# A change to a kernel

A Trainium2 kernel in Tile for eight cores. Each change is traced through the code before it is run; then its result is given, and at the end why.

## The inputs

From the reference program:

~~~python
D_MODEL = 1024
BATCH = 1
SEQ = 1024
DEPTH = 1
CHUNK = 64
EPS = 1e-6
SSM_HEADS = 16
SSM_HEAD_DIM = 64
SSM_D_INNER = SSM_HEADS * SSM_HEAD_DIM
SSM_GROUPS = 2
SSM_STATE = 128
SSM_CONV = 4
SSM_XBC = SSM_D_INNER + 2 * SSM_GROUPS * SSM_STATE
GDN_HEADS = 8
GDN_DK = 128
GDN_DV = 128
GDN_KEY = GDN_HEADS * GDN_DK
GDN_VAL = GDN_HEADS * GDN_DV
GDN_CONV = 4
GDN_QKV = 2 * GDN_KEY + GDN_VAL
D_FF = 4 * D_MODEL
FFN_CONV = 3
PLE_DIM = 256
IN_SIZES = (SSM_D_INNER, SSM_XBC, SSM_HEADS, GDN_QKV, GDN_VAL, GDN_HEADS, GDN_HEADS, 2 * D_MODEL)
IN_SPLITS = tuple(sum(IN_SIZES[:j + 1]) for j in range(len(IN_SIZES) - 1))
D_IN = sum(IN_SIZES)
kernel_name = 'hybrid_ssd_deltanet_parallel_gated_block'
~~~

The reference program's inputs, by name, type and shape, before any split over the cores:

~~~text
x: bfloat16 [1, 1024, 1024]
p: bfloat16 [1, 1, 1024, 256]
g_mix_pre: bfloat16 [1, 1024]
w_in: bfloat16 [1, 1024, 8736]
conv_ssm_w: bfloat16 [1, 4, 1536]
conv_ssm_b: bfloat16 [1, 1536]
ssm_dt_bias: bfloat16 [1, 16]
ssm_a_log: bfloat16 [1, 16]
ssm_d: bfloat16 [1, 16]
ssm_norm_g: bfloat16 [1, 1024]
conv_gdn_w: bfloat16 [1, 4, 3072]
gdn_dt_bias: bfloat16 [1, 8]
gdn_a_log: bfloat16 [1, 8]
gdn_norm_g: bfloat16 [1, 128]
w_br_ssm: bfloat16 [1, 1024, 1024]
w_br_gdn: bfloat16 [1, 1024, 1024]
w_out: bfloat16 [1, 1024, 1024]
g_mix_post: bfloat16 [1, 1024]
g_ffn_pre: bfloat16 [1, 1024]
w_ffn_gate: bfloat16 [1, 1024, 4096]
w_ffn_up: bfloat16 [1, 1024, 4096]
conv_ffn_w: bfloat16 [1, 3, 4096]
conv_ffn_b: bfloat16 [1, 4096]
w_ffn_down: bfloat16 [1, 4096, 1024]
g_ffn_post: bfloat16 [1, 1024]
w_ple_gate: bfloat16 [1, 1024, 1024]
w_ple_proj: bfloat16 [1, 256, 1024]
g_ple_post: bfloat16 [1, 1024]
~~~

## The kernel

This version passes the check below. Parts that the changes do not touch are left out, as marked.

~~~python
import contextlib
import numpy as np
import ml_dtypes
import concourse.bass as bass
from concourse import mybir
from concourse.libnrt import PhysicalAddress
from concourse.replica_groups import get_dma_mask_from_physical, logical_to_physical_core_id
from concourse.kernels.custom_comms.mesh import (
    tile_mesh_allgather_device,
    tile_mesh_alltoall_device,
)
F = mybir.ActivationFunctionType
ALU = mybir.AluOpType
BF = mybir.dt.bfloat16
F32 = mybir.dt.float32
G8 = [list(range(8))]
P = 128
S = 1024
D = 1024
HW = 130
EPS = 1e-6
NEG = -1e30
SILU = "silu_and_others"
LNEXP = "natural_log_exp_and_others"
GELU = "gelu_apprx_tanh_and_others"
TANH = "exp_and_others"
SIGM = "sigmoid_and_others"
def input_shard_spec():
    ax = ("core_a", "core_b", "hbm")
    return {"x": (None, ax, None), "p": (None, None, ax, None)}
def _consts():
# ... lines 32 to 47 left out
    return np.concatenate(mats, axis=1).astype(ml_dtypes.bfloat16)
def _bc(ap, n, axis):
    shape = list(ap.shape)
    a = ap.unsqueeze(axis)
    shape.insert(axis, n)
    return a.to_broadcast(shape)
def kernel(tc, ins, outs):
# ... lines 55 to 62 left out
    ACT = mybir.EngineType.Activation
    DVE = mybir.EngineType.DVE
    NOSYNC = mybir.DependencyInfo(mybir.DependencyClass.NoSync, mybir.DependencyReason.DATA)
# ... lines 66 to 73 left out
    def size(shape, dt):
        n = 2 if dt == BF else 4
        for s in shape[1:]:
            n *= s
        return (n + 31) // 32 * 32
    def at(name, shape, dt, off):
        return big.tile(shape, dt, name=name, offset=off)
    class Region:
        def __init__(self, start):
            self.o = start
        def __call__(self, name, shape, dt):
            o = self.o
            self.o += size(shape, dt)
            return at(name, shape, dt, o)
    NB = {"pj": 2, "m": 3, "f": 3}
    def bank(tag="m", shape=None, dt=F32):
        return ps.tile(shape or [P, 512], dt, name=f"ps_{tag}", tag=tag, bufs=NB[tag])
    v, s_, t_, g_ = nc.vector, nc.scalar, nc.tensor, nc.gpsimd
    def after(insts, target, reason):
        for x in insts if isinstance(insts, list) else [insts]:
            tc.add_manual_dep(
                x.ins, target.ins.name,
                mybir.DependencyInfo(mybir.DependencyClass.Sync, mybir.DependencyReason.DATA),
                reason=reason,
            )
    rp = Region(0)
    cst = rp("cst", [P, 13 * 128 + 48], BF)
    ident = cst[:, 0:128]
    ones = cst[:, 128:256]
    ucum = cst[:, 256:384]
    negi = cst[:, 384:512]
# ... lines 105 to 118 left out
    flagt = rp("flagt", [P, 2], F32)
# ... lines 120 to 127 left out
    xT = rp("xT", [P, 8, HW], BF)
# ... lines 129 to 146 left out
    wsm = rp("wsm", [P, 8, 4], BF)
# ... lines 148 to 157 left out
    def tiles(r, dct):
        return [r(n, sh, BF) for n, sh in dct]
    CH = [P, 8, 128]
# ... lines 161 to 191 left out
    BT, CT = tiles(rd, [("BT", [P, S]), ("CT", [P, S])])
    Brow, xdt = tiles(rd, [(n, CH) for n in ("Brow", "xdt")])
    Mh = [at(f"Mh{i}", CH, BF, c_off + 2048 + 2048 * i) for i in range(2)]
    prev = at("prev", CH, BF, c_off)
    xdd = at("xdd", CH, BF, c_off + 6144)
    rd.o += 8192
# ... lines 198 to 218 left out
    warm = at("warm", [P, 512], BF, c_off + 8192)
    mine = [at(f"mine{i}", [P, 512], BF, d_off + 1024 * i) for i in range(2)]
    xn = at("xn", [P, 1024], BF, d_off + 2048)
    re = Region(d_off + 24576)
    mga = re("mga", [P, 8, HW], F32)
    mgb = re("mgb", [P, 8, HW], F32)
    mixT = re("mixT", [P, 8, HW], BF)
    h2 = re("h2", [P, 8, HW], BF)
    x1 = re("x1", [P, 8, HW], BF)
    tmo = re("tmo", [P, 8, HW], BF)
    x1r = re("x1r", [P, 1024], BF)
    pprg = re("pprg", [P, 1024], F32)
# ... lines 231 to 238 left out
    assert re.o <= 212800, re.o
    def wload(nm, off, cnt, dst=None):
        dst = Wt[nm][:] if dst is None else dst
        return nc.sync.dma_start(out=dst, in_=w_in[:, bass.ds(off, cnt)].rearrange("(k p) f -> p k f", p=128))
    s_.dma_start(out=xrow[:], in_=x_d[:, :])
    nc.sync.dma_start(out=cst[:, 0:128], in_=cdram[:, 0:128])
    g_.dma_start(out=prg[:], in_=ins["g_mix_pre"][0, :].rearrange("(r c) -> r c", c=128))
    nc.sync.dma_start(out=cst[:, 128:], in_=cdram[:, 128:])
    pid = nc.sync.partition_id()
# ... lines 248 to 253 left out
    v.memset(warm[:], 1.0)
    def keep_warm(rhs, n):
        pw_ = bank("pj")
        for _ in range(n):
            t_.matmul(pw_[:], warm[:, 0:128], rhs, start=True, stop=True)
    keep_warm(warm[:], 10)
    v.memset(epst[:], EPS)
    v.memset(ones1[:], 1.0)
# ... lines 262 to 265 left out
    s_.preload_act_table_set(LNEXP)
    cg = ins["conv_gdn_w"][0]
    cs = ins["conv_ssm_w"][0]
    cb = ins["conv_ssm_b"]
    wload("k", offs["k"], 128)
    wload(None, pid + 6672, 1, wsm[:, :, 0:1])
    wload(None, pid + 6680, 1, wsm[:, :, 1:2])
    wload(None, pid * 2 + 2560, 2, wsm[:, :, 2:4])
    nc.sync.dma_start(out=prA[24:25, :], in_=cb[0:1, bass.ds(pid * 128, 128)])
    nc.sync.dma_start(out=prA[25:26, :], in_=cb[0:1, bass.ds(grp * 128 + 1024, 128)])
    nc.sync.dma_start(out=prA[26:27, :], in_=cb[0:1, bass.ds(grp * 128 + 1280, 128)])
    nc.sync.dma_start(out=prA[27:28, :], in_=ins["gdn_norm_g"][0:1, :])
    nc.sync.dma_start(out=scal[:, 0:2], in_=ins["ssm_dt_bias"][0, bass.ds(pid * 2, 2)].partition_broadcast(P))
    nc.sync.dma_start(out=scal[:, 2:4], in_=ins["ssm_a_log"][0, bass.ds(pid * 2, 2)].partition_broadcast(P))
    nc.sync.dma_start(out=scal[:, 6:7], in_=ins["gdn_dt_bias"][0, bass.ds(pid, 1)].partition_broadcast(P))
    nc.sync.dma_start(out=scal[:, 7:8], in_=ins["gdn_a_log"][0, bass.ds(pid, 1)].partition_broadcast(P))
    nc.sync.dma_start(out=scal[:, 4:6], in_=ins["ssm_d"][0, bass.ds(pid * 2, 2)].partition_broadcast(P))
    for a, o in ((1, 1024), (0, 0), (2, 2048)):
        g_.dma_start(out=prA[4 * a:4 * a + 4, :], in_=cg[:, bass.ds(gpid * 128 + o, 128)])
    g_.dma_start(out=prA[12:16, :], in_=cs[:, bass.ds(gpid * 128, 128)])
    g_.dma_start(out=prA[16:20, :], in_=cs[:, bass.ds(ggrp * 128 + 1024, 128)])
    g_.dma_start(out=prA[20:24, :], in_=cs[:, bass.ds(ggrp * 128 + 1280, 128)])
    qload = wload("q", offs["q"], 128)
    late = []
    late.append(wload("v", offs["v"], 128))
    for nm in ("xs", "B", "C", "z", "gate", "mg0", "mg1"):
        late.append(wload(nm, offs[nm], 128))
    late.append(nc.sync.dma_start(out=flagt[:], in_=flag_d[bass.ds(pid, 1), :].to_broadcast([P, 2])))
    r8 = lambda nme: ins[nme][0, :].rearrange("(r c) -> r c", c=128)
    for o, nme, n in ((0, "g_mix_post", 8), (8, "g_ffn_pre", 8), (16, "g_ffn_post", 8), (24, "ssm_norm_g", 8), (32, "conv_ffn_b", 32)):
        late.append(nc.sync.dma_start(out=prB[o:o + n, :], in_=r8(nme)))
    late.append(nc.sync.dma_start(out=pr2[:], in_=ins["conv_ffn_w"][0].rearrange("t (r c) -> (t r) c", c=128)))
    late.append(nc.sync.dma_start(out=prow[:], in_=ins["p"][0, 0, :, :]))
    for dst, nme in ((wbs, "w_br_ssm"), (wbg, "w_br_gdn")):
        late.append(nc.sync.dma_start(out=dst[:], in_=ins[nme][0].rearrange("(k p) f -> p k f", p=128)))
    C = {}
    co = [0]
    def col(name, n):
        o = co[0]
        co[0] += n
        C[name] = cols[:, o:o + n]
        return C[name]
    def rsq(dst, src, scale):
        s_.activation(dst, src, F.Ln, scale=scale, bias=epst[:])
        s_.activation(dst, dst, F.Exp, scale=-0.5)
    man = contextlib.ExitStack()
    man.enter_context(tc.manual_schedule(engines={ACT}))
    ss = col("ss", 3)
    rs = col("rs", 1)
    s_.activation(xn[:, 0:512], xrow[:, 0:512], F.Square, accum_out=ss[:, 0:1])
    v.scalar_tensor_tensor(xn[:, 512:1024], xrow[:, 512:1024], 1.0, xrow[:, 512:1024], ALU.mult, ALU.mult, accum_out=ss[:, 1:2])
    v.tensor_tensor(ss[:, 2:3], ss[:, 0:1], ss[:, 1:2], ALU.add)
    rsq(rs, ss[:, 2:3], 1.0 / D)
    v.tensor_scalar(dgx[:, 0, :], ident, rs, None, ALU.mult)
    dgi = v.scalar_tensor_tensor(dgx[:, 1, :], ident, rs, dgx[:, 0, :], ALU.mult, ALU.subtract)
    pg_ = bank("m", [P, 8], BF)
    t_.transpose(pg_[:], prg[:], ident[0:8, 0:8])
    gc_ = v.tensor_copy(gT[:], pg_[:])
    tc.add_manual_dep(gc_.ins, dgi.ins.name, NOSYNC, reason="chain first")
    gather = es.enter_context(contextlib.ExitStack())
    cc = gather.enter_context(tc.collective(replica_groups=G8, shared_outs=[h[:] for h in hT], sems=2))
    incs = []
    for i in range(2):
        pt = bank("f", [P, 4, 128], F32)
        for k in range(4):
            kk = i * 4 + k
            for d in range(2):
                t_.matmul(pt[:, k, :], xrow[:, kk * 128:(kk + 1) * 128], dgx[:, d, :], start=k == 0 and d == 0, stop=d == 1, skip_group_check=True)
        m3 = mine[i][:].rearrange("p (k t) -> p k t", k=4)
        if i == 0:
            v.tensor_tensor(m3, pt[:], _bc(gT[:, 0:4], 128, 2), ALU.mult)
        else:
            for k in range(4):
                lastev = s_.activation(m3[:, k, :], pt[:, k, :], F.Copy, scale=gT[:, 4 + k:5 + k])
        incs.append(cc.remote_dma_broadcast_einops(hT[i][:], mine[i][:], remote_sem=cc.sems[i], repeat="R p f -> S p R f"))
    after(qload, lastev, "gather first")
    keep_warm(mine[0][:], 14)
    for i in range(2):
        cc.wait_inc(cc.sems[i], incs[i], acquire=[hT[i][:]])
    gather.close()
    hk = [hT[k // 4][:].rearrange("p r (k t) -> p r k t", k=4)[:, :, k % 4, :] for k in range(8)]
    v.tensor_copy(uf[:], ucum)
    v.memset(onesf[:], 1.0)
    pt = bank("f", [P, 8, 128], BF)
    for k in range(8):
        ti = t_.transpose(pt[:, k, :], xrow[:, k * 128:(k + 1) * 128], ident)
        if k == 0:
            after(ti, lastev, "gather first")
    v.tensor_copy(xT[:, :, 2:HW], pt[:])
    def prc(i):
        return pTA[:, i:i + 1]
    def proj(nm, hf, evac, tag="pj"):
        pt = bank(tag, [P, 4, 128], F32)
        for k in range(8):
            i = t_.matmul(pt[:], Wt[nm][:, k, :], hk[k][:, hf * 4:(hf + 1) * 4, :], start=k == 0, stop=k == 7)
        if evac is None:
            return pt[:].rearrange("p r t -> p (r t)")
        evac(pt[:].rearrange("p r t -> p (r t)"), hf)
        return i
    def pad_ev(pad):
        def ev(pt, hf):
            s_.copy(pad[:, 3 + hf * 512:3 + (hf + 1) * 512], pt)
        return ev
    def conv_v(pad, acc, wbase, lo=0, n=1024):
        a = acc[:, lo:lo + n]
        i = v.tensor_scalar(a, pad[:, lo:lo + n], prc(wbase), None, ALU.mult)
        for j in range(1, 4):
            v.scalar_tensor_tensor(a, pad[:, lo + j:lo + j + n], prc(wbase + j), a, ALU.mult, ALU.add)
        return i
    def c8(g2):
        return slice(g2 * 4, g2 * 4 + 4)
    def tl(c):
        return slice(c * 128, (c + 1) * 128)
    def h3(a, g2):
        return a[:, g2 * 512:(g2 + 1) * 512].rearrange("p (c f) -> p c f", c=4)
    def vrow(dst, hl, src):
        h0, h1 = (hl[:, d, :].rearrange("p (c f) -> p c f", f=3) for d in range(2))
        v.tensor_copy(h0, src)
        v.tensor_tensor(h1, src, h0, ALU.subtract)
        pt = bank("m", [48, 128], BF)
        t_.transpose(pt[:], hl[:].rearrange("p a b -> p (a b)"), ident)
        return v.tensor_copy(dst[0:48, :], pt[:])
    def rowa(vt, f, g2, raw, tag):
        pt = bank(tag, [P, 4, 128], F32)
        for c in range(4):
            j = (g2 * 4 + c) * 3 + f
            t_.matmul(pt[:, c, :], sel[:, j:j + 1].to_broadcast([P, 128]), vt[:], start=c == 0, stop=raw is not None, skip_group_check=True)
        if raw is not None:
            s_.activation(raw[:, c8(g2), :], pt[:], F.Exp)
        return pt
    def rowm(pt, g2, mask, dst, vt, fb):
        t_.matmul(pt[:], ident, _bc(mask, 4, 1), start=False, stop=False, skip_group_check=True)
        t_.matmul(pt[:], vt[:], _bc(nsel[:, c8(g2), fb], 128, 2), start=False, stop=True, skip_group_check=True)
        s_.activation(dst[:, c8(g2), :], pt[:], F.Exp)
    pks = [bank("pj", [P, 4, 128], F32) for _ in range(2)]
    for kh in range(2):
        for hf in range(2):
            for k in range(kh * 4, kh * 4 + 4):
                last_ = t_.matmul(pks[hf][:], Wt["k"][:, k, :], hk[k][:, hf * 4:(hf + 1) * 4, :], start=k == 0, stop=k == 7)
            if kh == 1:
                pad_ev(pads[0])(pks[hf][:].rearrange("p r t -> p (r t)"), hf)
                if hf == 0:
                    first = last_
    after(late, first, "bulk loads behind the gather")
    pp = bank("f", [P, 28], BF)
    t_.transpose(pp[:], prA[:], ident[0:28, 0:28])
    v.tensor_copy(pTA[:], pp[:])
    for j in list(range(12, 16)) + list(range(4, 12)):
        g_.tensor_scalar(dg[:, j, :], ident, prc(12 + j if j < 12 else j - 12), None, ALU.mult)
    conv_v(pads[0], accs[0], 4, 0, 512)
    pcol = bank("f", [P, 8, 4], F32)
    for t in range(8):
        for k in range(8):
            t_.matmul(pcol[:, t, :], hk[k][:, t, :], wsm[:, k, :], start=k == 0, stop=k == 7)
    x4 = col("x4", 32).rearrange("p (c f) -> p c f", f=4)
    dtb = col("dtb", 3)
    v.tensor_copy(dtb[:, 0:1], scal[:, 6:7])
    v.tensor_copy(dtb[:, 1:3], scal[:, 0:2])
    v.tensor_scalar(x4[:, :, 0:1], pcol[:, :, 0:1], -1.0, None, ALU.mult)
    v.tensor_tensor(x4[:, :, 1:4], pcol[:, :, 1:4], _bc(dtb, 8, 1), ALU.add)
    ax = col("ax", 32).rearrange("p (c f) -> p c f", f=4)
    v.scalar_tensor_tensor(ax[:], x4[:], -1.0, x4[:], ALU.mult, ALU.min)
    conv_v(pads[0], accs[0], 4, 512, 512)
    coef = col("coef", 3)
    s_.activation(coef[:, 0:1], scal[:, 7:8], F.Exp)
    s_.activation(coef[:, 1:3], scal[:, 2:4], F.Exp)
    v.tensor_scalar(coef[:], coef[:], -1.0, None, ALU.mult)
    proj("q", 0, pad_ev(pads[1]))
    s_.activation(ax[:], ax[:], F.Exp)
    s_.activation(ax[:], ax[:], F.Ln, bias=ones1[:])
    proj("q", 1, pad_ev(pads[1]))
    sp = col("sp", 32).rearrange("p (c f) -> p c f", f=4)
    v.scalar_tensor_tensor(sp[:], x4[:], 0.0, ax[:], ALU.max, ALU.add)
    vals = col("vals", 24).rearrange("p (c f) -> p c f", f=3)
    v.tensor_tensor(vals[:], sp[:, :, 1:4], _bc(coef, 8, 1), ALU.mult)
    pcum = bank("f", [P, 48], F32)
    vflat = vals.rearrange("p c f -> p (c f)")
    t_.matmul(pcum[:, 0:24], uf[:], vflat, start=True, stop=True)
    t_.matmul(pcum[:, 24:48], onesf[:], vflat, start=True, stop=True)
    cum = col("cum", 24).rearrange("p (c f) -> p c f", f=3)
    last = col("last", 24).rearrange("p (c f) -> p c f", f=3)
# ... lines 447 to 454 left out
        pt = bank("f")
# ... lines 456 to 472 left out
    gc = cum[:, :, 0]
    V = col("V", 24).rearrange("p (c f) -> p c f", f=3)
    t1 = col("t1", 8)
    lnb = col("lnb", 8)
    v.tensor_scalar(lnb[:], sp[:, :, 0], -1.0, None, ALU.mult)
    v.tensor_tensor(t1[:], gc, lnb[:], ALU.add)
    v.tensor_tensor(V[:, :, 0], t1[:], lnrk, ALU.add)
    v.scalar_tensor_tensor(V[:, :, 1], lnrq, -0.5 * float(np.log(128.0)), gc, ALU.add, ALU.add)
    v.tensor_tensor(V[:, :, 2], gc, lnrk, ALU.subtract)
    vlast = vrow(vtg, vhl2, V[:])
    ex = col("ex", 8 * 7)
    b8 = lambda i, n=1: ex[:, 8 * i:8 * (i + n)]
    v.tensor_copy(b8(0), lnb[:])
    v.tensor_copy(b8(1), V[:, :, 0])
    v.tensor_tensor(b8(2), last[:, :, 0], V[:, :, 2], ALU.subtract)
    v.tensor_copy(ex[:, 24:40].rearrange("p (c f) -> p c f", f=2), last[:, :, 1:3])
    v.tensor_tensor(ex[:, 40:56].rearrange("p (c f) -> p c f", f=2), last[:, :, 1:3], cum[:, :, 1:3], ALU.subtract)
    dl = col("dl", 8)
    exo = col("exo", 56)
    units = [(vts, 1 + h, g2, Ea[h], Lh[h], 1 + h) for h in range(2) for g2 in range(2)]
    units += [(vtg, 1, g2, Eq, E2, 2) for g2 in range(2)]
    live = {}
    def unit(i):
        vt, f, g2, raw, dst, fb = units[i]
        live[i] = rowa(vt, f, g2, raw, "f")
    def unit_end(i):
        vt, f, g2, raw, dst, fb = units[i]
        rowm(live[i], g2, negi, dst, vt, fb)
    conv_v(pads[2], accs[1], 8, 0, 512)
    pq_ = []
    for i, nm in enumerate(("B", "C")):
        pt = bank("pj", [P, 260], F32)
        for k in range(8):
            t_.matmul(pt[:, 4:260].rearrange("p (r t) -> p r t", r=2), Wt[nm][:, k, :], hk[k][:, bass.ds(tq * 2, 2), :], start=k == 0, stop=k == 7, skip_group_check=True)
            t_.matmul(pt[:, 1:4].unsqueeze(1), Wt[nm][:, k, :], hk[k][:, bass.ds((tq * 2 + 7) % 8, 1), 125:128], start=False, stop=k == 7, skip_group_check=True)
        s_.copy(padq[:, i, 1:260], pt[:, 1:260])
        v.tensor_scalar(padq[:, i, 1:4], padq[:, i, 1:4], flagt[:, 1:2], None, ALU.mult)
    pts = [rowa(vtg, 0, g2, None, "m") for g2 in range(2)]
    for g2 in range(2):
        rowm(pts[g2], g2, negs, E1, vtg, 2)
    s_.activation(exo[:], ex[:], F.Exp)
    s_.activation(dl[:], last[:, :, 0], F.Exp)
    for c in range(8):
        g_.tensor_scalar(dgl[:, c, :], ident, dl[:, c:c + 1], None, ALU.mult)
    beta = exo[:, 0:8]
    kbes = exo[:, 8:16]
    kds = exo[:, 16:24]
    decl = exo[:, 24:40].rearrange("p (c f) -> p c f", f=2)
    v.tensor_scalar(kbes, kbes, -1.0, None, ALU.mult)
    dts = sp[:, :, 2:4]
    xds = col("xds", 16).rearrange("p (c f) -> p c f", f=2)
    v.tensor_tensor(xds[:], dts, exo[:, 40:56].rearrange("p (c f) -> p c f", f=2), ALU.mult)
    for g2 in range(2):
        pt = bank("m", [P, 4, 128], F32)
        for c in range(4):
            t_.matmul(pt[:, c, :], kT[:, tl(g2 * 4 + c)], kT[:, tl(g2 * 4 + c)], start=True, stop=True)
        v.tensor_tensor(TT[:, c8(g2), :], pt[:], E1[:, c8(g2), :], ALU.mult)
        v.tensor_tensor(TT[:, c8(g2), :], TT[:, c8(g2), :], _bc(ident, 4, 1), ALU.add)
    for g2 in range(2):
        pt = bank("m", [P, 4, 128], F32)
        for c in range(4):
            t_.matmul(pt[:, c, :], TT[:, g2 * 4 + c, :], ident, start=True, stop=True)
        v.tensor_tensor(X[:, c8(g2), :], pt[:], _bc(dmask[0], 4, 1), ALU.mult)
        v.tensor_tensor(XT[:, c8(g2), :], TT[:, c8(g2), :], _bc(dmask1t, 4, 1), ALU.mult)
    def qk_stage(g2):
        pt = bank("f", [P, 4, 128], F32)
        for c in range(4):
            t_.matmul(pt[:, c, :], kT[:, tl(g2 * 4 + c)], qT[:, tl(g2 * 4 + c)], start=True, stop=True)
        v.tensor_tensor(qkT[:, c8(g2), :], pt[:], E2[:, c8(g2), :], ALU.mult)
        g_.tensor_tensor(qdT[:, c8(g2), :], h3(qT, g2), Eq[:, c8(g2), :], ALU.mult)
    def krows(g2):
        pk = bank("f", [P, 4, 128], BF)
        for c in range(4):
            t_.transpose(pk[:, c, :], kT[:, tl(g2 * 4 + c)], ident)
        s_.copy(krow[:, c8(g2), :], pk[:])
        bsl = lambda a: _bc(a[:, c8(g2)], 128, 2)
        g_.tensor_tensor(vk[:, c8(g2), 128:256], krow[:, c8(g2), :], bsl(kbes), ALU.mult)
        g_.tensor_tensor(kd[:, c8(g2), :], krow[:, c8(g2), :], bsl(kds), ALU.mult)
    def rows_stage(g2):
        pv = bank("f", [P, 4, 128], BF)
        for c in range(4):
            t_.transpose(pv[:, c, :], vT[:, tl(g2 * 4 + c)], ident)
        v.tensor_tensor(vk[:, c8(g2), 0:128], pv[:], _bc(beta[:, c8(g2)], 128, 2), ALU.mult)
    def level(lv, fill=None):
        for g2 in range(2):
            pt = bank("m", [P, 4, 128], F32)
            for c in range(4):
                t_.matmul(pt[:, c, :], TT[:, g2 * 4 + c, :], X[:, g2 * 4 + c, :], start=True, stop=True)
            v.tensor_tensor(Fm[:, c8(g2), :], pt[:], _bc(dmask[lv], 4, 1), ALU.mult)
        done = fill() if fill else None
        for g2 in range(2):
            if lv < 6:
                px = bank("m", [P, 4, 128], F32)
                for c in range(4):
                    t_.matmul(px[:, c, :], XT[:, g2 * 4 + c, :], Fm[:, g2 * 4 + c, :], start=True, stop=True)
                s_.copy(X[:, c8(g2), :], px[:])
            px2 = bank("pj", [P, 4, 128], F32)
            for c in range(4):
                t_.matmul(px2[:, c, :], Fm[:, g2 * 4 + c, :], XT[:, g2 * 4 + c, :], start=True, stop=True)
            if g2 == 0:
                s_.copy(XT[:, c8(g2), :], px2[:])
            else:
                v.tensor_copy(XT[:, c8(g2), :], px2[:])
        if done:
            done()
    def silu_ev(dst):
        def ev(pt, hf):
            s_.activation(dst[:, hf * 512:(hf + 1) * 512], pt, F.Silu)
        return ev
    for f in (unit, unit_end):
# ... lines 583 to 585 left out
    tc.add_manual_dep(cv.ins, vlast.ins.name, NOSYNC, reason="chain first")
    v4 = lambda a: a.rearrange("p c (h f) -> p c h f", h=2)
    def ssm_rows(g2):
        px = bank("f", [P, 4, 128], BF)
        pb = bank("f", [P, 4, 128], BF)
        for c in range(4):
            t_.transpose(px[:, c, :], xsT[:, tl(g2 * 4 + c)], ident)
        for c in range(4):
            t_.transpose(pb[:, c, :], BT[:, tl(g2 * 4 + c)], ident)
        s_.copy(Brow[:, c8(g2), :], pb[:])
        s_.copy(xsr[:, c8(g2), :], px[:])
        (g_, v)[g2].tensor_tensor(v4(xdd[:, c8(g2), :]), v4(xsr[:, c8(g2), :]), _bc(xds[:, c8(g2), :], 64, 3), ALU.mult)
    def ssm_cb(g2):
        pt = bank("f", [P, 4, 128], F32)
        for c in range(4):
            t_.matmul(pt[:, c, :], BT[:, tl(g2 * 4 + c)], CT[:, tl(g2 * 4 + c)], start=True, stop=True)
        s_.copy(cbs[:, c8(g2), :], pt[:])
    def ssm_state(g2):
        pst = bank("f", [P, 4, 128], F32)
        n = 4 - g2
        for c in range(n):
            t_.matmul(pst[:, c, :], Brow[:, g2 * 4 + c, :], xdd[:, g2 * 4 + c, :], start=True, stop=True)
        s_.copy(pse[:, g2 * 4:g2 * 4 + n, :], pst[:, 0:n, :])
        for c in range(n):
            cc_ = g2 * 4 + c
            for h in range(2):
                hs = slice(64 * h, 64 * h + 64)
                v.scalar_tensor_tensor(prev[:, cc_ + 1, hs], prev[:, cc_, hs], decl[:, cc_, h:h + 1], pse[:, cc_, hs], ALU.mult, ALU.add)
    def xs_fill(hf):
        def go():
            pt = proj("xs", hf, None, "f")
            return lambda: pad_ev(pads[0])(pt, hf)
        return go
# ... lines 619 to 623 left out
    for i in range(2):
        pt = bank("f")
        for j in range(4):
            t_.matmul(pt[:, 0:256], dg[:, 4 + 4 * i + j, :], padq[:, i, 1 + j:257 + j], start=j == 0, stop=j == 3)
        s_.activation(bcs[:, 256 * i:256 * i + 256], pt[:, 0:256], F.Silu, bias=prc(25 + i))
    v.tensor_copy(bcs[:, 512:528].rearrange("p (k t) -> p k t", k=8), xT[:, :, 128:130])
    tile_mesh_allgather_device(tc, bcr[:], bcs[:], "R p f -> S p R f", replica_groups=G8)
    level(2, xs_fill(1))
    krows(0)
    krows(1)
    for hf in range(2):
        s_.activation(vT[:, hf * 512:hf * 512 + 512], accs[1][:, hf * 512:hf * 512 + 512], F.Silu)
    qk_stage(0)
    qk_stage(1)
    for i, dst in enumerate((CT, BT)):
        g_.tensor_copy(dst[:].rearrange("p (r t) -> p r t", r=4), bcr[:, bass.ds(ggrp * 4, 4), 256 * (1 - i):256 * (1 - i) + 256])
    g_.tensor_copy(xT[:, :, 0:2].unsqueeze(1), bcr[:, bass.ds((gpid + 7) % 8, 1), 512:528].rearrange("p r (k t) -> p r k t", k=8))
    def silu_fill(nm, hf, dst):
        def go():
            pt = proj(nm, hf, None, "f")
            return lambda: silu_ev(dst)(pt, hf)
        return go
    level(3, silu_fill("gate", 0, gs))
    for hf in range(2):
        conv_v(pads[0], accs[0], 12, hf * 512, 512)
    level(4, silu_fill("gate", 1, gs))
    rows_stage(0)
    rows_stage(1)
    for hf in range(2):
        s_.activation(xsT[:, hf * 512:(hf + 1) * 512], accs[0][:, hf * 512:(hf + 1) * 512], F.Silu, bias=prc(24))
    level(5, silu_fill("z", 0, zs))
    for i in range(4):
        h, g2 = i // 2, i % 2
        g_.tensor_tensor(Ch[h][:, c8(g2), :], h3(CT, g2), Ea[h][:, c8(g2), :], ALU.mult)
    level(6, silu_fill("z", 1, zs))
    g_.memset(prev[:, 0, :], 0.0)
    for g4 in range(4):
        pu = bank("m", [P, 2, 256], F32)
        for c in range(2):
            cc = g4 * 2 + c
            t_.matmul(pu[:, c, :], XT[:, cc, :], vk[:, cc, :], start=True, stop=True)
        if g4 % 2 == 0:
            s_.copy(uw[:, g4 * 2:g4 * 2 + 2, :], pu[:])
        else:
            v.tensor_copy(uw[:, g4 * 2:g4 * 2 + 2, :], pu[:])
    for g2 in range(2):
        pm = bank("m", [P, 4, 128], F32)
        pw = bank("m", [P, 4, 128], F32)
        for c in range(4):
            cc = g2 * 4 + c
            t_.matmul(pm[:, c, :], uw[:, cc, 128:256], kd[:, cc, :], start=c == 0, stop=False, skip_group_check=True)
            t_.matmul(pw[:, c, :], uw[:, cc, 128:256], qkT[:, cc, :], start=True, stop=True)
        t_.matmul(pm[:], ident, dgl[:, c8(g2), :], start=False, stop=True, skip_group_check=True)
        s_.copy(MT[:, c8(g2), :], pm[:])
        v.tensor_tensor(Qe[:, c8(g2), :], qdT[:, c8(g2), :], pw[:], ALU.add)
    pots = []
    for cc in range(8):
        if cc < 7:
            psc = bank("m", [P, 128], F32)
            t_.matmul(psc[:], kd[:, cc, :], uw[:, cc, 0:128], start=True, stop=cc == 0)
            if cc > 0:
                t_.matmul(psc[:], MT[:, cc, :], St[:, cc, :], start=False, stop=True)
            v.tensor_copy(St[:, cc + 1, :], psc[:])
        if cc % 4 == 0:
            pot = bank("m", [P, 4, 128], F32)
            pots.append(pot)
        t_.matmul(pot[:, cc % 4, :], uw[:, cc, 0:128], qkT[:, cc, :], start=True, stop=cc == 0)
        if cc > 0:
            t_.matmul(pot[:, cc % 4, :], St[:, cc, :], Qe[:, cc, :], start=False, stop=True)
    for g2 in range(2):
        ssm_rows(g2)
    for g2 in range(2):
        g_.tensor_tensor(v4(xdt[:, c8(g2), :]), v4(xsr[:, c8(g2), :]), _bc(dts[:, c8(g2), :], 64, 3), ALU.mult)
    for g2 in range(2):
        ssm_cb(g2)
        for h in range(2):
            v.tensor_tensor(Mh[h][:, c8(g2), :], cbs[:, c8(g2), :], Lh[h][:, c8(g2), :], ALU.mult)
    ssm_state(0)
    ssm_state(1)
    s_.preload_act_table_set(LNEXP)
    g_.memset(sendy[:, 0, 0:2], 0.0)
    g_.memset(sendg[:, 0, 0:2], 0.0)
    sm = sendm[:].rearrange("p c (a f) -> p c a f", a=2)
    g_.memset(sm[:, 0, :, 0:2], 0.0)
    def mg_ev(i):
        def ev(pt, hf):
            s_.copy(sm[:, c8(hf), i, 2:HW], pt.rearrange("p (c f) -> p c f", c=4))
        return ev
    opss = []
    def onorm_a(g2):
        s_.activation(osq[g2][:], pots[g2][:], F.Square)
        pss = bank("m")
        t_.matmul(pss[:], ones, osq[g2][:], start=True, stop=True)
        opss.append(pss)
    def onorm_b(g2):
        pss = opss[g2]
        s_.activation(orl[g2][:], pss[:], F.Ln, scale=1.0 / 128, bias=epst[:])
        s_.activation(orl[g2][:], orl[g2][:], F.Exp, scale=-0.5)
        v.tensor_tensor(osg[g2][:].rearrange("p (c f) -> p c f", c=4), pots[g2][:], h3(gs, g2), ALU.mult)
        v.scalar_tensor_tensor(sendg[:, c8(g2), 2:HW], osg[g2][:].rearrange("p (c f) -> p c f", c=4), prc(27), orl[g2][:].rearrange("p (c f) -> p c f", c=4), ALU.mult, ALU.mult)
    v.tensor_scalar(dD[:, 0:64], ident[:, 0:64], scal[:, 4:5], None, ALU.mult)
    v.tensor_scalar(dD[:, 64:128], ident[:, 64:128], scal[:, 5:6], None, ALU.mult)
    onorm_a(0)
    onorm_b(0)
# ... lines 728 to 735 left out
    for g2 in range(2):
        py = bank("f", [P, 4, 128], F32)
        t_.matmul(py[:], dD[:], xsT[:, g2 * 512:(g2 + 1) * 512], start=True, stop=False, skip_group_check=True)
        for c in range(4):
            cc = g2 * 4 + c
            for h in range(2):
                hs = slice(64 * h, 64 * h + 64)
                t_.matmul(py[hs, c, :], xdt[:, cc, hs], Mh[h][:, cc, :], start=False, stop=cc == 0, skip_group_check=True)
                if cc > 0:
                    t_.matmul(py[hs, c, :], prev[:, cc, hs], Ch[h][:, cc, :], start=False, stop=True, skip_group_check=True)
        v.tensor_tensor(sendy[:, c8(g2), 2:HW], py[:], h3(zs, g2), ALU.mult)
    v.tensor_copy(sendy[:, 1:8, 0:2], sendy[:, 0:7, 128:130])
    with tc.collective(replica_groups=G8, shared_outs=[recvg[:], recvy[:], recvm[:]], sems=3) as cc:
        incs = []
        for i, (dst, src) in enumerate(((recvg, sendg), (recvy, sendy), (recvm, sendm))):
            incs.append(cc.remote_dma_broadcast_einops(dst[:], src[:], remote_sem=cc.sems[i], rearrange="R P S F -> S P R F"))
        touch = g_.tensor_copy(scr[:, 0:1], sm[:, 7, 1, 2:3])
        for i, dst in enumerate((recvg, recvy, recvm)):
            cc.wait_inc(cc.sems[i], incs[i], acquire=[dst[:]])
    nc.sync.dma_start(out=wo[:], in_=ins["w_out"][0].rearrange("(k p) f -> p k f", p=128))
    slots = [c_off, g_off, d_off, wb_off, a_off]
    gw = []
# ... lines 758 to 764 left out
    def load_group(g):
        wg, wu, wd = gw[g]
        cs_ = slice(g * 512, (g + 1) * 512)
        return [
            nc.sync.dma_start(out=wg[:], in_=ins["w_ffn_gate"][0][:, cs_].rearrange("(k p) f -> p k f", p=128)),
            nc.sync.dma_start(out=wu[:], in_=ins["w_ffn_up"][0][:, cs_].rearrange("(k p) f -> p k f", p=128)),
            nc.sync.dma_start(out=wd[:], in_=ins["w_ffn_down"][0][cs_, :].rearrange("(k p) f -> p k f", p=128)),
        ]
    load_group(0)
    nc.sync.dma_start(out=gple[:], in_=ins["g_ple_post"][0, :].partition_broadcast(P))
    nc.sync.dma_start(out=wpp[:], in_=ins["w_ple_proj"][0].rearrange("(k p) f -> p k f", p=128))
    g1l = load_group(1)
    late = [nc.sync.dma_start(out=wpg[:], in_=ins["w_ple_gate"][0].rearrange("(k p) f -> p k f", p=128))]
    late += load_group(2)
    after(late, touch, "bulk loads behind the exchange")
    load_group(3)
    pp = bank("m", [P, 64], BF)
    t_.transpose(pp[:], prB[:], ident[0:64, 0:64])
    v.tensor_copy(pTB[:], pp[:])
    pp = bank("m", [P, 96], BF)
    t_.transpose(pp[:], pr2[:], ident[0:96, 0:96])
    v.tensor_copy(cwT[:], pp[:])
    pp = bank("m", [P, 2, 128], BF)
    for k in range(2):
        t_.transpose(pp[:, k, :], prow[:, k * 128:(k + 1) * 128], ident)
    v.tensor_copy(pT[:], pp[:])
    H = [slice(0, 512), slice(512, 1024)]
    def prb(i):
        return pTB[:, i:i + 1]
    alt = [0]
    def bk(shape=None, dt=F32):
        alt[0] += 1
        return bank("mf"[alt[0] % 2], shape, dt)
# ... lines 798 to 800 left out
    def tmm(w, rhs, post, between=None):
        for m0 in range(0, 8, 3):
            mm = min(3, 8 - m0)
            pt = bk([P, 3, HW])
            for mi in range(mm):
                for k in range(8):
                    t_.matmul(pt[:, mi, :], w[:, k, (m0 + mi) * 128:(m0 + mi + 1) * 128], rhs[:, k, :], start=k == 0, stop=k == 7)
            if between and m0 == 0:
                between()
            post(pt, m0, mm)
    def post_g(pt, m0, mm):
        v.scalar_tensor_tensor(mga[:, m0:m0 + mm, :], rm[:, m0:m0 + mm, 1, :], 1.0, pt[:, 0:mm, :], ALU.add, ALU.mult)
    def post_s(pt, m0, mm):
        v.scalar_tensor_tensor(mgb[:, m0:m0 + mm, :], rm[:, m0:m0 + mm, 0, :], 1.0, pt[:, 0:mm, :], ALU.add, ALU.mult)
        v.tensor_tensor(mixT[:, m0:m0 + mm, :], mgb[:, m0:m0 + mm, :], mga[:, m0:m0 + mm, :], ALU.add)
    def post_o(pt, m0, mm):
        s_.activation(sqb[:, m0:m0 + mm, :], pt[:, 0:mm, :], F.Square)
        v.tensor_tensor(mga[:, m0:m0 + mm, :], pt[:, 0:mm, :], _bc(pTB[:, m0:m0 + mm], HW, 2), ALU.mult)
    def gstat():
        rgt = stat[:, 0:2 * HW].rearrange("p (a f) -> p a f", a=2)
# ... lines 821 to 827 left out
            s_.activation(rm[:, :, a, :], rm[:, :, a, :], F.Tanh, scale=0.5)
        s_.preload_act_table_set(LNEXP)
        for k in range(8):
            v.scalar_tensor_tensor(ysn[:, k, :], recvy[:, k, :], prb(24 + k), rgt[:, k // 4, :], ALU.mult, ALU.mult)
    tmm(wbg, recvg, post_g, gstat)
    tmm(wbs, ysn, post_s)
    tmm(wo, mixT, post_o)
    def norm_rows(dst, n, sc=1.0):
        pn_ = bank("pj", [P, HW])
        for k in range(8):
            t_.matmul(pn_[:, 0:n], ones, sqb[:, k, 0:n], start=k == 0, stop=k == 7)
        rsq(dst, pn_[:, 0:n], sc / D)
    rsf = stat[:, 0:8]
    rs1 = stat[:, 2 * HW:3 * HW]
    rs2 = stat[:, 3 * HW:4 * HW]
    def norm_rows(dst, sc):
        pn_ = bank("pj", [P, HW])
        for k in range(8):
            t_.matmul(pn_[:], ones, sqb[:, k, :], start=k == 0, stop=k == 7)
        rsq(dst, pn_[:], sc)
    load_group(4)
    norm_rows(rs1, 0.25 / D)
    pqs = [bk() for _ in range(2)]
    for hf in range(2):
        for k in range(2):
            t_.matmul(pqs[hf][:], pT[:, k, :], wpp[:, k, H[hf]], start=k == 0, stop=k == 1)
        s_.copy(ppr[:, H[hf]], pqs[hf][:])
    for eng, a, b in ((v, 0, 3), (g_, 6, 8), (v, 3, 6)):
        hs = slice(a, b)
        eng.tensor_tensor(tmo[:, hs, :], mga[:, hs, :], _bc(rs1, b - a, 1), ALU.mult)
        eng.tensor_tensor(x1[:, hs, :], tmo[:, hs, :], xT[:, hs, :], ALU.add)
        s_.activation(sqb[:, hs, :], x1[:, hs, :], F.Square)
    norm_rows(rs2, 1.0 / D)
    s_.preload_act_table_set(GELU)
    pls = [bk() for _ in range(2)]
    for ks in ((0, 1, 2), (6, 7), (3, 4, 5)):
        for hf in range(2):
            for k in ks:
                t_.matmul(pls[hf][:], x1[:, k, 2:HW], wpg[:, k, H[hf]], start=k == 0, stop=k == 5)
    for k in range(8):
        xg = v.tensor_scalar(mga[:, k, :], x1[:, k, :], prb(8 + k), None, ALU.mult)
    for hf in range(2):
        pprg_i = v.scalar_tensor_tensor(pprg[:, H[hf]], pqs[hf][:], 32.0, gple[:, H[hf]], ALU.mult, ALU.mult)
        tc.add_manual_dep(pprg_i.ins, xg.ins.name, NOSYNC, reason="chain first")
    for hf in range(2):
        hs = slice(4 * hf, 4 * hf + 4)
        v.tensor_tensor(h2[:, hs, :], mga[:, hs, :], _bc(rs2, 4, 1), ALU.mult)
        v.tensor_scalar(h2[:, hs, 0:2], h2[:, hs, 0:2], flagt[:, 0:1], None, ALU.mult)
    for hf in range(2):
        s_.copy(lgx[:, H[hf]], pls[hf][:])
    g_.memset(nhalf[:], -0.5)
    cts = [mga[:, i, 0:128] for i in range(4)]
    gls = [ysn[:, i, 0:128] for i in range(4)]
    acts = [mixT[:, i, 0:128] for i in range(8)]
    pd = [bank("pj", [P, 4, 128], F32) for _ in range(2)]
    pend = []
    def down(j, act):
        wd = gw[j // 4][2]
        for m in range(8):
            t_.matmul(pd[m // 4][:, m % 4, :], wd[:, j % 4, m * 128:(m + 1) * 128], act, start=(j == 0 and m % 4 == 0), stop=j == 31, skip_group_check=True)
    glu = []
    def act_part(j, pu):
        ct, gl, act = cts[j % 4], gls[j % 4], acts[j % 8]
        s_.activation(gl, ct, F.Gelu_apprx_tanh)
        v.tensor_tensor(act, pu[:], gl, ALU.mult)
        pend.append((j, act))
        if len(pend) > (3 if j < 26 else 4):
            down(*pend.pop(0))
    for j in range(32):
        if j % 4 == 0 and 0 < j < 16:
            load_group(4 + j // 4)
        if j == 12:
            pt = bank("f", [P, 8, 128], BF)
            for k in range(8):
                t_.transpose(pt[:, k, :], x1[:, k, 2:HW], ident)
            s_.copy(x1r[:], pt[:].rearrange("p a b -> p (a b)"))
        wg, wu, wd = gw[j // 4]
        jc = slice((j % 4) * 128, (j % 4 + 1) * 128)
        pg = bank("m", [P, HW], F32)
        for k in range(8):
            t_.matmul(pg[:], wg[:, k, jc], h2[:, k, :], start=k == 0, stop=k == 7)
        pu = bank("f", [P, 128], F32)
        for k in range(8):
            t_.matmul(pu[:], wu[:, k, jc], h2[:, k, 2:HW], start=k == 0, stop=k == 7)
        ct = cts[j % 4]
        cw = lambda tap: cwT[:, tap * 32 + j:tap * 32 + j + 1]
        s_.activation(ct, pg[:, 2:HW], F.Identity, scale=cw(2), bias=prb(32 + j))
        v.scalar_tensor_tensor(ct, pg[:, 1:HW - 1], cw(1), ct, ALU.mult, ALU.add)
        v.scalar_tensor_tensor(ct, pg[:, 0:HW - 2], cw(0), ct, ALU.mult, ALU.add)
        glu.append((j, pu))
        if len(glu) > 1:
# ... lines 919 to 922 left out
    with tc.manual_schedule(engines={DVE}):
        s_.preload_act_table_set(SIGM)
        f3 = lambda hf: slice(4 * hf, 4 * hf + 4)
        for hf in range(2):
            s_.activation(sqb[:, f3(1 - hf), 0:128], pd[1 - hf][:], F.Square)
            for a, b in ((0, 2), (2, 4)):
                v.tensor_tensor(fgT[:, 4 * hf + a:4 * hf + b, :], pd[hf][:, a:b, :], _bc(pTB[:, 16 + 4 * hf + a:16 + 4 * hf + b], 128, 2), ALU.mult)
        Q = [slice(0, 512), slice(512, 768), slice(768, 1024)]
        pqs = [bk([P, q.stop - q.start]) for q in Q]
        pn_ = bk([P, 8])
        px = bk([P, 8, 128], BF)
        def fmm(j, ks):
            for k in ks:
                t_.matmul(pqs[j][:], fgT[:, k, :], wpg[:, k, Q[j]], start=k == 0, stop=k == 7)
# ... lines 937 to 942 left out
        for k in range(8):
            t_.transpose(px[:, k, :], fgT[:, k, :], ident)
        pxf = px[:].rearrange("p a b -> p (a b)")
        sqf = sqb[:].rearrange("p a b -> p (a b)")
        def logit(j):
            q = Q[j]
            v.scalar_tensor_tensor(lgs[:, q], pqs[j][:], rsf[:, 1:2], lgx[:, q], ALU.mult, ALU.add)
            s_.activation(sg[:, q], lgs[:, q], F.Sigmoid)
        def erow(j):
            q = Q[j]
            v.tensor_tensor(er[:, q], sg[:, q], ppr[:, q], ALU.mult)
            s_.activation(sqf[:, q], er[:, q], F.Square, accum_out=rsf[:, 2 + j:3 + j])
        W = [slice(256 * i, 256 * i + 256) for i in range(4)]
        def x2row(q):
            v.scalar_tensor_tensor(x2r[:, q], pxf[:, q], rsf[:, 1:2], x1r[:, q], ALU.mult, ALU.add)
        def egrow(eng, j):
            q = Q[j]
            eng.tensor_tensor(eg[:, q], sg[:, q], pprg[:, q], ALU.mult)
        v.tensor_scalar(rsf[:, 0:1], pn_[:, 0:1], 1.0 / D, EPS, ALU.mult, ALU.add)
        g_.tensor_tensor(rsf[:, 1:2], rsf[:, 0:1], nhalf[:], ALU.pow)
        logit(0)
        logit(1)
# ... lines 965 to 968 left out
        x2row(slice(0, 256))
        egrow(g_, 0)
        egrow(g_, 1)
        v.tensor_scalar(rsf[:, 5:6], rsf[:, 2:3], rsf[:, 3:4], D * EPS, ALU.add, ALU.add)
        v.tensor_tensor(rsf[:, 6:7], rsf[:, 5:6], rsf[:, 4:5], ALU.add)
        egrow(v, 2)
        x2row(slice(256, 1024))
        g_.tensor_tensor(rsf[:, 7:8], rsf[:, 6:7], nhalf[:], ALU.pow)
        fos, evs = [], []
        for i, hs in enumerate(W):
            w = hs.stop - hs.start
            fos.append(at(f"fo{i}", [P, w], BF, slots[0] + hs.start * 2))
            evs.append(at(f"ev{i}", [P, 8, w], BF, slots[0] + 2048 + hs.start * 16))
            g_.memset(evs[i][:], 0.0)
            v.scalar_tensor_tensor(fos[i][:], eg[:, hs], rsf[:, 7:8], x2r[:, hs], ALU.mult, ALU.add)
    man.close()
    with tc.collective(replica_groups=G8, shared_outs=[e[:] for e in evs], sems=4) as cc:
        for arm in tc.SwitchCoreId([mybir.EngineType.Pool]):
            r = arm.logical % 8
            roots = [logical_to_physical_core_id(arm.logical - r + q, arm.node_id_4) for q in range(8)]
            root = PhysicalAddress.from_phys(roots[0], node_id=arm.node_id_4)
            mask = get_dma_mask_from_physical(arm.pa.phys, root.phys)
            for i in range(4):
                cc.remote_dma(evs[i][:, r, :], fos[i][:], remote_sem=cc.sems[i], pid=root.pnc, routing_id=root.rid, dma_engine_mask=mask)
            if r == 0:
                total = sum(get_dma_mask_from_physical(q, root.phys).bit_count() for q in roots)
                for i in range(4):
                    cc.wait_inc(cc.sems[i], total, acquire=[evs[i][:]])
    for i, hs in enumerate(W):
        nc.sync.dma_start(out=out[0].rearrange("(r p) f -> p r f", p=128)[:, :, hs], in_=evs[i][:])
    es.close()
~~~

## The check

Each version is built for the chip and then run in the instruction-level simulator with its race detector on. The run must end, and the outputs must be finite and agree with the reference within bounds. A version can fail by a data race, a semaphore race, a deadlock, NaN or inf, wrong values, a read of memory that it has not written, or a refusal by the build. The simulator fills memory that was never written with NaN and refuses most reads of bytes that still belong to an earlier tile. Tile gives a tile its slot at its first write; tiles of one tag take their slots in the order in which the code first writes them, while other ready work may be reordered; a deadlock over slots is found when the kernel is built.

## Change 1, to the kernel above

~~~diff
--- before.py
+++ after.py
@@ -339,7 +339,7 @@
                 lastev = s_.activation(m3[:, k, :], pt[:, k, :], F.Copy, scale=gT[:, 4 + k:5 + k])
         incs.append(cc.remote_dma_broadcast_einops(hT[i][:], mine[i][:], remote_sem=cc.sems[i], repeat="R p f -> S p R f"))
     after(qload, lastev, "gather first")
-    keep_warm(mine[0][:], 14)
+    keep_warm(mine[0][:], 12)
     for i in range(2):
         cc.wait_inc(cc.sems[i], incs[i], acquire=[hT[i][:]])
     gather.close()
@@ -394,10 +394,14 @@
             s_.activation(raw[:, c8(g2), :], pt[:], F.Exp)
         return pt
     def rowm(pt, g2, mask, dst, vt, fb):
-        t_.matmul(pt[:], ident, _bc(mask, 4, 1), start=False, stop=False, skip_group_check=True)
+        if mask is not None:
+            t_.matmul(pt[:], ident, _bc(mask, 4, 1), start=False, stop=False, skip_group_check=True)
         t_.matmul(pt[:], vt[:], _bc(nsel[:, c8(g2), fb], 128, 2), start=False, stop=True, skip_group_check=True)
         s_.activation(dst[:, c8(g2), :], pt[:], F.Exp)
+        if mask is None:
+            g_.affine_select(out=dst[:, c8(g2), :], in_=dst[:, c8(g2), :], pattern=[[0, 4], [1, 128]], compare_op=ALU.is_ge, fill=0.0, base=0, channel_multiplier=-1)
     pks = [bank("pj", [P, 4, 128], F32) for _ in range(2)]
+    pcol = bank("f", [P, 8, 4], F32)
     for kh in range(2):
         for hf in range(2):
             for k in range(kh * 4, kh * 4 + 4):
@@ -406,6 +410,9 @@
                 pad_ev(pads[0])(pks[hf][:].rearrange("p r t -> p (r t)"), hf)
                 if hf == 0:
                     first = last_
+        for k in range(kh * 4, kh * 4 + 4):
+            for t in range(8):
+                t_.matmul(pcol[:, t, :], hk[k][:, t, :], wsm[:, k, :], start=k == 0 and t == 0, stop=k == 7, skip_group_check=True)
     after(late, first, "bulk loads behind the gather")
     pp = bank("f", [P, 28], BF)
     t_.transpose(pp[:], prA[:], ident[0:28, 0:28])
@@ -413,10 +420,6 @@
     for j in list(range(12, 16)) + list(range(4, 12)):
         g_.tensor_scalar(dg[:, j, :], ident, prc(12 + j if j < 12 else j - 12), None, ALU.mult)
     conv_v(pads[0], accs[0], 4, 0, 512)
-    pcol = bank("f", [P, 8, 4], F32)
-    for t in range(8):
-        for k in range(8):
-            t_.matmul(pcol[:, t, :], hk[k][:, t, :], wsm[:, k, :], start=k == 0, stop=k == 7)
     x4 = col("x4", 32).rearrange("p (c f) -> p c f", f=4)
     dtb = col("dtb", 3)
     v.tensor_copy(dtb[:, 0:1], scal[:, 6:7])
@@ -497,7 +500,7 @@
         live[i] = rowa(vt, f, g2, raw, "f")
     def unit_end(i):
         vt, f, g2, raw, dst, fb = units[i]
-        rowm(live[i], g2, negi, dst, vt, fb)
+        rowm(live[i], g2, None, dst, vt, fb)
     conv_v(pads[2], accs[1], 8, 0, 512)
     pq_ = []
     for i, nm in enumerate(("B", "C")):
@@ -852,10 +855,15 @@
         for k in range(2):
             t_.matmul(pqs[hf][:], pT[:, k, :], wpp[:, k, H[hf]], start=k == 0, stop=k == 1)
         s_.copy(ppr[:, H[hf]], pqs[hf][:])
+    chain = None
     for eng, a, b in ((v, 0, 3), (g_, 6, 8), (v, 3, 6)):
         hs = slice(a, b)
-        eng.tensor_tensor(tmo[:, hs, :], mga[:, hs, :], _bc(rs1, b - a, 1), ALU.mult)
-        eng.tensor_tensor(x1[:, hs, :], tmo[:, hs, :], xT[:, hs, :], ALU.add)
+        ti = eng.tensor_tensor(tmo[:, hs, :], mga[:, hs, :], _bc(rs1, b - a, 1), ALU.mult)
+        if a == 3:
+            tc.add_manual_dep(ti.ins, chain.ins.name, NOSYNC, reason="chain first")
+        xi = eng.tensor_tensor(x1[:, hs, :], tmo[:, hs, :], xT[:, hs, :], ALU.add)
+        if a == 0:
+            chain = xi
         s_.activation(sqb[:, hs, :], x1[:, hs, :], F.Square)
     norm_rows(rs2, 1.0 / D)
     s_.preload_act_table_set(GELU)
@@ -866,13 +874,13 @@
                 t_.matmul(pls[hf][:], x1[:, k, 2:HW], wpg[:, k, H[hf]], start=k == 0, stop=k == 5)
     for k in range(8):
         xg = v.tensor_scalar(mga[:, k, :], x1[:, k, :], prb(8 + k), None, ALU.mult)
+    v.tensor_scalar(mga[:, :, 0:2], mga[:, :, 0:2], flagt[:, 0:1], None, ALU.mult)
     for hf in range(2):
         pprg_i = v.scalar_tensor_tensor(pprg[:, H[hf]], pqs[hf][:], 32.0, gple[:, H[hf]], ALU.mult, ALU.mult)
         tc.add_manual_dep(pprg_i.ins, xg.ins.name, NOSYNC, reason="chain first")
     for hf in range(2):
         hs = slice(4 * hf, 4 * hf + 4)
         v.tensor_tensor(h2[:, hs, :], mga[:, hs, :], _bc(rs2, 4, 1), ALU.mult)
-        v.tensor_scalar(h2[:, hs, 0:2], h2[:, hs, 0:2], flagt[:, 0:1], None, ALU.mult)
     for hf in range(2):
         s_.copy(lgx[:, H[hf]], pls[hf][:])
     g_.memset(nhalf[:], -0.5)
~~~

### Trace

1. The diff, hunk by hunk:
 - `keep_warm(mine[0][:], 12)`: two fewer dummy matmuls into one `pj` bank.
 - `rowm`: the mask matmul becomes optional. With None, an in-place `g_.affine_select` on `dst[:, c8(g2), :]` follows the Exp.
 - `pcol` (tag `f`, [P,8,4] F32) is created before the `pks` loop. Its 64 matmuls are split over `kh`, with k outside and t inside and a new start rule, and the old block is removed.
 - `unit_end` passes None, which touches `Lh[0]`, `Lh[1]` and `E2`.
 - The `x1` loop gains a NoSync edge from the third trip's first op to the first trip's add.
 - The flag multiply moves from `h2[:, hs, 0:2]` to `mga[:, :, 0:2]`.

2. `keep_warm`: does anyone read `pw_`? No line does. Every matmul has `start=True, stop=True` on one tile, so 12 or 14 leave the same state. No semaphore count depends on it.

3. `pcol` accumulation. Do eight groups in one bank wipe each other's bits? First trip, kh=0, k=0, t=0: `start=k == 0 and t == 0` is True, so the bank's bits are cleared and columns 0..3 are written. At k=0, t=1: start is False, bits for columns 4..7 are clear, so it overwrites. The same holds up to t=7 (columns 28..31). Middle trip, k=4, t=0: start False, bits set, so it adds. Last trip, k=7, t=7: adds, stop True. The Trainium skill's PSUM page names this idiom: one `first_mm` first in the bank, then later groups on disjoint columns. All outputs span 128 partitions, so no quadrant is partly covered. The old form `start=k == 0` with t outside finished each group before the next began, so both forms give the same sums. This depends on the k=0, t=0 matmul going first. Tile's dependencies are at bank level and TensorE matmuls complete in program order, and the gather's `pt[:, k, :]` tile relies on the same shape of group.

4. Are the operands of the moved matmuls ready? `wsm` is written by the three `wload(None, ...)` calls: columns 0, 1 and 2:4, four in all, each over the full [P,8,n]. They come before `qload` and are not in `late`. `hk[k]` for k=0..3 reads `hT[0]` and for k=4..7 `hT[1]`, both acquired by `cc.wait_inc` before `gather.close()`. Every read is after its writer, and Tile tracks the DMA writes.

5. Can the move close a cycle? `late` waits on `first`, the kh=1, hf=0, k=7 matmul. The kh=0 `pcol` matmuls now precede it and need `wsm`, whose DMAs sit ahead of `late` on the sync queue. No member of `late` is needed by `pcol`. No cycle forms.

6. Slots of tag `f` (3). First writes in order: gather pt0, gather pt1, the `xT` transpose, then `pcol`, then `pp`. `pcol` takes pt0's slot, free after the DVE multiply into `mine[0]`. `pp` takes pt1's, free after the last `s_.activation` of the gather. `pcol` is released by the two `x4` writes, which need `scal` (loaded early on sync) and `dtb`. The next `f` tile, `pcum`, needs the third slot, free after the copy into `xT`. Only the order of `pcol` and `pp` swapped. The two `pj` banks hold `pks`, which is unchanged. No slot waits on itself.

7. `rowm` with None: is the PSUM group still whole? `rowa` starts at c=0, fills c=1..3 on cleared bits, and ACT reads it for `raw`. The remaining matmul has `start=False, stop=True` over all 512 columns, where the bits are set, so it adds. `skip_group_check=True` is kept. The result is a_t − b_s, without the negative mask. The write after ACT's read is ordered by Tile's bank tracking.

8. Is the selected triangle right? The affine value is 0 + (−1)·p + 0·c + 1·t. It is kept where t ≥ p. Samples: p=0 keeps all t; p=64 keeps t=64..127; p=127 keeps only t=127. In `qk_stage`, kT is stationary and qT is moving, so partition is the key time and free is the query time; causal with diagonal means t ≥ p. `ssm_cb` has BT stationary and CT moving, the same layout. `_consts` is left out, so `negi` itself cannot be read, but its use as the inclusive mask beside `negs`, the strict one for `E1`, agrees. The pattern [[0,4],[1,128]] covers the [P,4,128] slice exactly.

9. Is the new operand legal? `dst` is SBUF (`Lh`, `E2`) and GpSimd touches no PSUM here. In and out are the same slice, element for element. Each core reads its own partitions, written by ACT, and Tile adds that wait. The readers, `Mh` on DVE and `qkT` on DVE, come later in the code and read the same bytes, so they wait for Pool. Is `dst` read between the Exp and the select? No printed line does so.

10. What does the Exp now produce below the diagonal? For t < p the exponent is gc_t − gc_p ≥ 0, largest at p=127, t=0: the sum of 127 decay steps. Exp passes fp32's range near 88.7, an average of about 0.70 per step. `vals` is −exp(a_log)·softplus(...). The input draws are not printed, so the size cannot be fixed. If it overflows, +inf sits in a strictly lower entry. Does it travel? `affine_select` chooses `fill=0.0` there instead of multiplying, so inf becomes 0 before `Mh` or `qkT` multiplies. No 0·inf arises. The outputs stay finite. What remains is an objection to an intermediate inf, and the stated requirement is finite outputs. The risk stays open but is bounded. `E1` keeps its `negs` mask, so nothing there changes.

11. Could the select arrive late on Pool and deadlock? ACT is in code order, and each Exp depends on PE only. Pool's select depends on that Exp. Nothing ACT issues before it waits for the select. The lines that call `unit_end` are partly left out; no cycle shows.

12. The `x1` chain. Trips are (v,0,3), (g_,6,8), (v,3,6). At a=0, `chain = xi`. At a=6 neither branch runs. At a=3, `ti` gets an edge to `chain`, which is set, on the same engine, DVE. NoSync on one queue only orders issue, and the two ops touch disjoint slices 0:3 and 3:6, so no data relies on it. The edge runs forward in code order.

13. The flag move. `mga[:, :, 0:2]` is multiplied after all eight `xg` writes and before `h2`'s read. `h2` = mga·rs2 then carries flag·mga·rs2 in columns 0:2, the same product as before. `flagt` is [P,2] F32, loaded in `late`. Does anyone else read `mga` columns 0:2 in between? `cts` reuses columns 0:128 only after `h2`, with the overlap tracked. `pprg_i` still depends on `xg`, which is still the k=7 op. Whether core 0's columns are finite is unaltered.

14. Weighing. The accumulation flags, slots, loads, triangle and flag algebra close on printed lines. The riskiest new access is the unmasked Exp into `dst`, which may hold inf for a moment. The line that closes it is the `g_.affine_select(... fill=0.0 ...)` ahead of every multiply. If the version fails, an inf on the way is the likeliest form. The forecast is a pass.

Verdict before the run: it passes the check (chance of passing: 70 in 100).

### Result

The version produced NaN or inf.

~~~text
concourse.bass_interp.WorkerFailure: Worker process crashed during simulation: 1 (exit code 1), 4 (exit code 1), 5 (exit code 1), 6 (exit code 1), 7 (exit code 1)
Worker 1 raised bass_rust.NonfiniteError: dt.float32@ps_f_699_set:[[512, 128], [1, 512]]_acted has 37 nonfinite elements, 0.05645751953125%
(The other workers' errors are in this exception's `raised`, and on stderr.)
~~~

## Trying a fix

Step 10 found this: the unmasked Exp overflows below the diagonal. Worker 1's message names `ps_f_699`, 512 fp32 columns, with 37 nonfinite elements after an activation. The simulator stops at that Exp, before `fill=0.0` acts. The exponent needs an upper bound; restoring `negi` would undo the change.

~~~diff
--- before.py
+++ after.py
@@ -398,4 +398,6 @@
             t_.matmul(pt[:], ident, _bc(mask, 4, 1), start=False, stop=False, skip_group_check=True)
         t_.matmul(pt[:], vt[:], _bc(nsel[:, c8(g2), fb], 128, 2), start=False, stop=True, skip_group_check=True)
+        if mask is None:
+            v.tensor_scalar(pt[:], pt[:], 80.0, None, ALU.min)
         s_.activation(dst[:, c8(g2), :], pt[:], F.Exp)
         if mask is None:
~~~

Exp of at most 80 is about 5.5e34, finite in fp32 and bf16, and the select then zeroes those entries. Kept entries have nonpositive decay differences plus modest norm logarithms, so the bound leaves them alone. The fp32 write to PSUM is legal and Tile orders it between matmul and Exp. No slot is added. A slot wait around the left-out unit calls, or a later fault hidden by the crash, remains possible; a pass is likelier. Chance of passing: 86 in 100.

The patched version passed the check.

The run confirms that a bound of 80.0 before the Exp keeps it finite and that the select still zeroes the discarded triangle; the patched version was not run on a chip. It cures the fault and keeps the change, but each Exp that `rowm` issues with `mask` None now waits for a Vector-engine instruction as well as for the Tensor engine. "restoring `negi` would undo the change" is too strong: only the mask removal would go. "modest norm logarithms" rests on lines that are not printed.

## Why change 1 failed

The rule that decides the case is that the simulator inspects an activation's own result, so an inf counts as a failure even where a later instruction would replace it. The message reports nonfinite elements in the result of an activation on a tile of tag `f`; it does not name the function. The patched run ties it to the Exp in `rowm`, since the patch only bounds the input of that Exp where `mask` is None, and the version then passes. Before the change, the matmul of `ident` with `_bc(mask, 4, 1)` protected these lines, since `negi` likely made the exponent strongly negative there.

On a chip the inf would likely be overwritten by the fill before `Mh` or `qkT` reads it; this was not run.

The trace in hindsight. Step 10 derived the overflow and then closed it with "The outputs stay finite" and "the stated requirement is finite outputs". The check names "NaN or inf" among the ways to fail, beside its demand for finite outputs, and the run shows that this covers an intermediate value. The step also gave the exponent as gc_t − gc_p for every unit, although `V[:, :, 1]` and `V[:, :, 2]` add `lnrq`, `lnrk` and `-0.5 * float(np.log(128.0))` for `E2`, so neither its sign nor its threshold of 0.70 per step holds exactly there. Step 14 repeated the error by letting the fill "ahead of every multiply" close the risk, although the fill comes after the Exp. The patched version puts its bound before the Exp instead.

The printed code also gave a scale. `vals` is softplus times `-exp(a_log)`; softplus(0) is about 0.693, and with a_log = 0 that makes 127 steps about 88.0, already near the limit. The draws are not printed, but modestly larger steps cross it. Step 7 saw the mask removed and step 8 checked the triangle; neither asked what the mask did to the exponent's range.

To carry over. When a mask added before an Exp is replaced by a select after it, bound the unmasked exponent over the discarded triangle against about 88.7, because the simulator rejects an inf at the activation itself even if a later fill would remove it.
